# A change to a kernel

A Trainium2 kernel in raw Bass. Each change is traced through the code before it is run; then its result is given, and at the end why.

## The inputs

From the reference program:

~~~python
D_MODEL = 1024
BATCH = 1
SEQ = 512
DEPTH = 2
MLSTM_HEADS = 4
MLSTM_DH = 64
MLSTM_CHUNK = 64
CONV_K = 4
HGRN_HEADS = 4
HGRN_DK = 64
HGRN_DV = 64
HGRN_CHUNK = 32
SWA_Q_HEADS = 8
SWA_KV_HEADS = 2
SWA_DH = 64
WINDOW = 128
ROPE_THETA = 500000.0
ROT_DIM = SWA_DH // 4
D_FF = 4 * D_MODEL
PLE_DIM = 256
EPS = 1e-6
MLSTM_W = MLSTM_HEADS * MLSTM_DH
HGRN_KW = HGRN_HEADS * HGRN_DK
HGRN_VW = HGRN_HEADS * HGRN_DV
SWA_QW = SWA_Q_HEADS * SWA_DH
SWA_KVW = SWA_KV_HEADS * SWA_DH
MIX_W = MLSTM_W + HGRN_VW + SWA_QW
IN_SPLITS = (MLSTM_W, MLSTM_W, MLSTM_W, MLSTM_W, MLSTM_HEADS, MLSTM_HEADS,
             HGRN_KW, HGRN_KW, HGRN_VW, HGRN_VW, SWA_QW, SWA_KVW, SWA_KVW)
IN_W = 4 * MLSTM_W + 2 * MLSTM_HEADS + 2 * HGRN_KW + 2 * HGRN_VW + SWA_QW + 2 * SWA_KVW
N_MIXERS = 3
NORM_EPS = 1e-6
BLOCK = 128
NEG_INF = -1e30
SWA_HEADS = 16
SWA_KV_HEADS_2 = 4
SWA_HEAD_DIM = D_MODEL // SWA_HEADS
SWA_GROUP = SWA_HEADS // SWA_KV_HEADS_2
SWA_WINDOW = 128
RWKV_HEAD_DIM = 64
def setup_inputs(seed=0):
    out = dict(first_inputs(seed))
    for name, value in second_inputs(seed + 1).items():
        if name != "x":
            out[name + "_2"] = value
    return out
def setup_inputs(seed=0):
    import zlib
    import numpy as np
    out = dict(_drawn_inputs(seed))
    spreads = {}
    factors = {'mlstm_conv_b': 6.212,
     'mlstm_norm_g': 3.077,
     'hgrn_lb_logits': 8.0,
     'hgrn_norm_g': 2.853,
     'swa_q_norm_g': 8.0,
     'swa_k_norm_g': 8.0,
     'swa_sinks': 43.776,
     'ple_norm_g': 6.588,
     'ffn_conv_b_2': 5.32,
     'swa_q_gain_2': 8.0,
     'swa_k_gain_2': 8.0,
     'swa_sinks_2': 8.0,
     'rwkv_w1_2': 4.353,
     'rwkv_w2_2': 4.658,
     'rwkv_lnx_w_2': 4.765,
     'rwkv_lnx_b_2': 44.607}
    for name, (base, spread) in spreads.items():
        noise = np.random.default_rng([zlib.crc32(name.encode()), seed]).standard_normal(out[name].shape)
        drawn = base * np.exp(spread * noise) if base else spread * noise
        out[name] = jnp.asarray(drawn.astype(out[name].dtype))
    for name, factor in factors.items():
        out[name] = (out[name] * factor).astype(out[name].dtype)
    return out
~~~

## The kernel

This version passes the check below. Parts that the changes do not touch are left out, as marked.

~~~python
import math
from contextlib import ExitStack, contextmanager
import numpy as np
import concourse.bass as bass
from concourse import mybir
F32 = mybir.dt.float32
F32R = mybir.dt.float32r
I32 = mybir.dt.int32
ALU = mybir.AluOpType
ACT = mybir.ActivationFunctionType
AX_X = mybir.AxisListType.X
P = 128
S = 512
NT = S // P
# ... lines 15 to 18 left out
HD = 64
# ... lines 20 to 28 left out
RW_CHUNK = 64
# ... lines 30 to 37 left out
def columns(*named):
    at, places = 0, {}
    for name, width in named:
        places[name] = at
        at += width
    return places, at
# ... lines 44 to 46 left out
V2, V2_W = columns(("tok_g", DT), ("ch_g", DT), ("conv_w", 3 * 2 * GT), ("conv_b", 2 * GT))
VS, VS_W = columns(("q_g", 1), ("k_g", 1), ("sinks", 16))
# ... lines 49 to 61 stand in the diff
    c[:, CONSTS["ident"]:CONSTS["ident"] + P] = i == j
    c[:, CONSTS["ones"]:CONSTS["ones"] + P] = 1.0
# ... lines 64 to 72 left out
    for row in range(8):
        k, head = row // 2, row % 2
        c[head * HD:(head + 1) * HD, CONSTS["rows_in"] + k * 8 + row] = 1.0
        at = CONSTS["rows_out"] + k * P + head * HD
# ... lines 77 to 80 left out
        for part in range(3):
            m[32 * part + h, MASKS["pick"] + h * P:MASKS["pick"] + (h + 1) * P] = 1.0
        m[h, MASKS["groups"] + 32 * h:MASKS["groups"] + 32 * (h + 1)] = 1.0
        at = (h // 2) * P
# ... lines 85 to 90 left out
        w, at = 1 << (n - 1), MASKS["levels"] + n * HG_W
# ... lines 92 to 95 left out
    r = np.zeros((P, RMASKS_W), np.float32)
    i, j = i % RW_CHUNK, np.arange(HD)[None, :]
    def table(name, ones, level=0):
        r[:, RMASKS[name] + level * HD:RMASKS[name] + (level + 1) * HD] = ones
# ... lines 100 to 109 stand in the diff
@contextmanager
def stage(nc, name, *signals):
    with ExitStack() as held:
        sems, numbers = {}, []
        for signal in signals:
            word, _, count = signal.partition("*")
            made = [held.enter_context(nc.semaphore(f"{name}_{word}{j}", num=FIRST_SEMAPHORE + len(numbers) + j)) for j in range(int(count or 1))]
            numbers += [s.num for s in made]
            sems[word] = made if count else made[0]
        block = held.enter_context(ExitStack())
        yield block.enter_context(nc.Block(no_gpsimd_drain=True)), sems
        block.close()
        nc.all_engine_barrier(sems_to_clear=range(min(numbers), max(numbers) + 1))
def spread(ap, n):
    return ap.unsqueeze(1).broadcast_to([ap.shape[0], n, ap.shape[1]])
def load(nc, name, pairs):
    with stage(nc, name, "loaded") as (block, s):
        @block.sync
        def _(sp):
            for dst, src in pairs:
                sp.dma_start(dst, src).then_inc(s["loaded"], 16)
            sp.wait_ge(s["loaded"], 16 * len(pairs))
def two_views(nc, held, name, shape):
    whole = held.enter_context(nc.sbuf_tensor(name, shape, F32))
    at = nc.sbuf_base - 4 * int(np.prod(shape[1:]))
# ... lines 135 to 149 left out
    for part in (high, mid, low):
# ... lines 151 to 155 left out
def band_attention(nc, name, m, f, dst):
    q, k_dup, v_tok, sinks, pairs, reach = f.q, f.k_dup, f.v_tok, f.sinks, f.pairs, (-1, 0, 1)
# ... lines 158 to 164 left out
    with ExitStack() as tmp:
        def sb(name_, shape, dtype=F32):
            return tmp.enter_context(nc.sbuf_tensor(f"{name}_{name_}", shape, dtype))
# ... lines 168 to 194 left out
        with stage(nc, name, "parts_ready", "scored", "max_ready", "scaled_max", "neg_ready", "sink_in", "exp_ready",
                   "den_ready", "rec_ready", "scaled", "turned*2", "pt_ready*2", "summed", "out") as (block, s):
            @block.vector
            def _(dve):
# ... lines 199 to 222 left out
            def _(act):
# ... lines 224 to 235 left out
                def take(n):
# ... lines 237 to 254 left out
            def _(pe):
                pe.wait_ge(s["parts_ready"], 2)
                def scores(n):
# ... lines 258 to 263 left out
                    for slot in range(slots):
                        for y in range(2):
                            lo = y * HD
                            mm = nc.tensor.matmul(scores_of(n)[:, y, slot, :], q[lo:lo + HD, q_tile(n, slot), b * P:(b + 1) * P],
                                                  k_dup[lo:lo + HD, g, (h + 2 * slot) // 4, t[0] * P:(t[-1] + 1) * P], start=False, stop=True,
                                                  skip_group_check=True)
# ... lines 270 to 280 left out
                def outputs(n):
# ... lines 282 to 285 left out
                    for slot in range(slots):
                        to = q_tile(n, slot)
# ... lines 288 to 303 left out
class Weave:
    def __init__(self, *programs):
        self.waiting = [(next(program), n, program) for n, program in enumerate(programs)]
    def until(self, last):
        while self.waiting:
# ... lines 309 to 311 left out
            _, n, program = self.waiting.pop(0)
# ... lines 313 to 661 left out
class Attended:
# ... lines 663 to 665 left out
    pairs = 2
# ... lines 667 to 820 left out
def mixers(nc, m, f, dst, table=None):
# ... lines 822 to 829 left out
    with ExitStack() as tmp, stage(nc, f"mixers{f.layer}", *signals) as (block, s):
        def sb(name, shape, dtype=F32):
            return tmp.enter_context(nc.sbuf_tensor(f"mix{f.layer}_{name}", shape, dtype))
# ... lines 833 to 835 left out
        def const(name, at, n=P):
# ... lines 837 to 984 left out
        A, packed = sb("A", [P, 2, 2 * NT, P]), sb("packed", [P, 2, 2 * NT, HG_W])
# ... lines 986 to 1313 left out
    def __init__(self, weights, base, tiles, ks, rhs, arrived, parts=1, after_first=None, on_act=None, on_dve=None, on_pool=None, last=0, in_step=False, urgent=False):
        self.weights, self.base, self.tiles, self.ks, self.parts = weights, base, tiles, ks, parts
# ... lines 1316 to 1329 left out
    bank, wait_free = Linear.bank, Linear.wait_free
class Weights:
    def __init__(self, nc, held, name, ks):
        def sb(what, shape, dtype):
            return held.enter_context(nc.sbuf_tensor(f"{name}_{what}", shape, dtype))
# ... lines 1335 to 1339 left out
def chain(nc, name, m, w, linears, signals, act_first=None, dve_first=None, pool_first=None, sp_first=None, sp_last=None, behind=None, sp_behind=None, banks=BANKS, warming=0, sp_second=None):
# ... lines 1341 to 1354 left out
        lin, t, part = slots[n]
# ... lines 1356 to 1365 left out
    with stage(nc, name, f"loaded*{RING}", "w_hi_ready", "w_lo_ready", "slots_used", "small_done", f"bank_free*{banks}", *signals) as (block, s):
# ... lines 1367 to 1469 left out
        def _(pool):
# ... lines 1471 to 1551 left out
def added_to_x(nc, m, weights, base, ks, source, then=None, parts=1, in_step=False):
# ... lines 1553 to 1581 left out
def squared_relu_mlp(nc, m, a, layer, normed, then, hidden, post):
# ... lines 1583 to 1585 left out
    for n in range(2):
# ... lines 1587 to 1608 left out
        after = {0: post.sums} if n == 0 else None
# ... lines 1610 to 1744 left out
def first_and_second_block(nc, m, a, y, tiles, more_tables, vec_swa):
    with ExitStack() as held:
        def sb(name, shape, dtype=F32):
            return held.enter_context(nc.sbuf_tensor(f"first_{name}", shape, dtype))
# ... lines 1749 to 1751 left out
        m.masks = sb("masks", [P, MASKS_W])
# ... lines 1753 to 1841 left out
    linears, at = [], 0
    for n, tiles in enumerate(FFN_PARTS):
        count = 2 * tiles
        def weight(tap, t, at=at):
            return vec[:, V2["conv_w"] + tap * 2 * GT + 2 * at + t:V2["conv_w"] + tap * 2 * GT + 2 * at + t + 1]
        def bias(t, at=at):
            return vec[:, V2["conv_b"] + 2 * at + t:V2["conv_b"] + 2 * at + t + 1]
        def on_dve(dve, s, lin, t, at=at, count=count, weight=weight, n=n):
# ... lines 1850 to 1869 left out
        def on_act(act, s, lin, t, at=at, count=count, weight=weight, bias=bias, n=n):
# ... lines 1871 to 1886 left out
        def on_pool(pool, s, lin, t, at=at, count=count):
# ... lines 1888 to 1898 left out
def out_and_ffn(nc, m, a, name, w_out, vec, layer, out_t=None, inputs=None):
    with ExitStack() as own:
        def sb(what, shape, dtype):
            return own.enter_context(nc.sbuf_tensor(f"{name}_{what}", shape, dtype))
# ... lines 1903 to 1927 left out
class WkvInputs:
    OUT = 4
    def __init__(self, nc, m, a, w, own, inputs, hid, parts, acc):
# ... lines 1931 to 1937 left out
        self.table = own.enter_context(nc.sbuf_tensor("wkv_table", [P, 1], F32))
# ... lines 1939 to 1945 left out
        second = [hid[:, k, :] for k in range(2 * DT)]
        third = [hid[:, 2 * DT + k, :] for k in range(DT)] + [m.x_parts[:, k, :] for k in range(DT)]
        self.homes = {"r": first, "w": second, "k": third, "a": first, "v": second, "g": third}
        self.order = ["r", "w", "k", "a", "v", "g"]
# ... lines 1950 to 1961 left out
        at = [0, 0, 2, 4, 6, 8, 10, 13, 16]
# ... lines 1963 to 2141 left out
        down.on_act, down.on_dve, down.on_pool, down.last = on_act, on_dve, on_pool, 1
SUMMED, FRONT, MIDDLE, SEED, MERGE, APPLY = 0, 3, 19, 25, 29, 69
# ... lines 2144 to 2149 stand in the diff
        for tt in range(2):
            order.append((tt, level, False))
            if level:
                order.append((2 + tt, level - 1, True))
# ... lines 2154 to 2160 stand in the diff
            return tmp.enter_context(nc.sbuf_tensor(f"heads_{name}", shape, F32))
        L = m.sq
        t8 = m.x
        masks = sb("masks", [P, RMASKS_W])
# ... lines 2165 to 2168 left out
        A = sb("A", [P, 2, S])
        R = sb("R", [P, 2, 2, S])
        BK = sb("BK", [P, 2, 2, 2, S])
        M0 = sb("M0", [P, NT, 4, HD])
# ... lines 2173 to 2176 left out
        U = sb("U", [P, 2, NT, 4, HD])
        X = sb("X", [P, NT, 4, HD])
# ... lines 2179 to 2184 stand in the diff
        grown = sb("grown", [P, 2, HD])
        y = sb("y", [P, S])
# ... lines 2187 to 2190 left out
            return vec[:, VR[name] + c:VR[name] + c + 1]
        def turned(ap, d):
# ... lines 2193 to 2198 stand in the diff
            return slice(i * HD, (i + n) * HD)
        def half(hh):
# ... lines 2201 to 2203 left out
        def by_chunk(row):
            return row[:].rearrange("p (t u n) -> p u t n", t=NT, u=2)
# ... lines 2206 to 2218 stand in the diff
                   "bw_taken", "y_ready", "y_sums", "centred", "squared", "var_sums", "tail_root", "tail_inverse", "scaled", "shifted", "gated") as (block, s):
            @block.sync
            def _(sp):
                def fetch(w, c):
                    sp.dma_start(L[:, w, :], keep[w][c]).then_inc(s["loaded"][w], 16)
                for c in range(DT):
# ... lines 2225 to 2238 left out
                    if c == 0:
                        sp.dma_start(masks[:], a["rmasks"]).then_inc(s["masks_in"], 16)
                    if c >= 1:
                        sp.wait_ge(s["r_ready"], 2 * c)
                        sp.wait_ge(s["bonus_in"], c)
# ... lines 2244 to 2264 left out
            def _(pe):
# ... lines 2266 to 2292 left out
                def gram_r(c, t):
                    if t == 0:
                        pe.wait_ge(s["u0_taken"], 2 * c + 2)
                        pe.wait_ge(s["r_ready"], 2 * c + 2)
                    else:
                        pe.wait_ge(s["mr_ready"], 4 * c + t)
                    for d in range(2):
                        for k in range(2):
                            for hh, u in diagonals():
                                lo, at = half(hh), packed(2 * t + u)
                                mm = nc.tensor.matmul(m.ps[half(u), 2 + hh, packed(2 * d + k)], BK[lo, c % 2, k, d, at], R[lo, c % 2, d, at],
                                                      start=True, stop=True, skip_group_check=True)
                    mm.then_inc(s["gram_r"], 1)
                def gram_a(c, t):
                    if t == 0:
# ... lines 2308 to 2314 stand in the diff
                        for d in range(2):
                            for hh, u in diagonals():
                                lo, at = half(hh), packed(2 * t + u)
                                lhsT, rhs = (A[lo, d, at], BK[lo, c % 2, 0, d, at]) if k == 0 else (BK[lo, c % 2, 1, d, at], A[lo, d, at])
# ... lines 2319 to 2324 stand in the diff
                        pe.wait_ge(s["loaded"][V_], 16 * (c + 1))
                        pe.wait_ge(s["v_turned"], c + 1)
# ... lines 2327 to 2330 left out
                    elif n >= 2:
                        pe.wait_ge(s["turned_taken"], 8 * c + n - 1)
# ... lines 2333 to 2335 left out
                    mm.then_inc(s["turned"], 1)
                def mean_sums(c, main):
                    pe.wait_ge(s["y_ready"], c + 1)
                    if main:
                        pe.wait_ge(s["turned_taken"], 8 * (c + 2) + 8)
                    nc.tensor.matmul(m.ps[:, 0, :], m.head_ones, y[:], start=True, stop=True).then_inc(s["y_sums"], 1)
                def kk_sums(c):
                    pe.wait_ge(s["squares_ready"], c + 1)
                    if c >= 1:
                        pe.wait_ge(s["turned_taken"], 8 * c)
                    nc.tensor.matmul(m.ps[:, 1, :], m.head_ones, t8[:, KK, :], start=True, stop=True).then_inc(s["kk_sums"], 1)
                def bonus_sums(c):
                    pe.wait_ge(s["bonus_in"], c + 1)
                    pe.wait_ge(s["ma_ready"], 8 * c + 8)
# ... lines 2350 to 2353 left out
                def seed(c, t):
# ... lines 2355 to 2359 left out
                    nc.tensor.matmul(m.ps[:, 2 + t, packed(0, 4)], m.ident, flat(XT[:, t, :, :]), start=True, stop=True).then_inc(s["seeded"], 1)
                def inner(c, t, level):
                    u = unit(c, t, level)
                    pe.wait_ge(s["nm_ready"], u + 1)
                    if level == 0 and t == 0:
                        if c >= 2:
                            pe.wait_ge(s["tail_root"], c - 1)
                        else:
                            pe.wait_ge(s["turned_taken"], 8 * c + 8)
                    elif level == 0 and t == 1:
                        if c + 1 < DT:
                            pe.wait_ge(s["root_ready"], c + 2)
                        else:
                            pe.wait_ge(s["turned_taken"], 8 * c + 8)
                    else:
                        pe.wait_ge(s["inner_taken"], u - 1)
                    if level >= 1:
                        pe.wait_ge(s["xt_taken"], unit(c, t, level - 1) + 1)
                    for i in range(4):
                        for chunk in (half(0), half(1)):
                            mm = nc.tensor.matmul(m.ps[chunk, t % 2, packed(i)], NM[chunk, u % PARTS_AHEAD, i, :], XT[chunk, t, i, :],
                                                  start=True, stop=True, skip_group_check=True)
                    mm.then_inc(s["inner_ready"], 1)
                def outer(c, t, level):
                    u = unit(c, t, level)
# ... lines 2385 to 2391 stand in the diff
                            mm = nc.tensor.matmul(m.ps[chunk, 2 + t, packed(i)], X[chunk, t, i, :], T1[chunk, t % 2, i, :],
                                                  start=False, stop=True, skip_group_check=True)
# ... lines 2394 to 2399 left out
                def zv(c, pair):
                    if c >= 1:
                        pe.wait_ge(s["mr_ready"], 4 * c)
                    pe.wait_ge(s["ma_ready"], 8 * c + 8)
                    pe.wait_ge(s["turned_taken"], 8 * c + 8)
                    for t, inst, d, e, at in each(pair):
                        for chunk in (half(0), half(1)):
                            mm = nc.tensor.matmul(m.ps[chunk, 2 + pair, at:at + HD], M2[chunk, t, inst, :], tok[chunk, c % 2, d, t, KIND_V, e],
# ... lines 2408 to 2414 stand in the diff
                                                  start=True, stop=True, skip_group_check=True)
                    mm.then_inc(s["wt_ready"], 1)
# ... lines 2417 to 2452 left out
                def scan_beat(c, k):
                    if not 0 <= c < DT:
                        return
                    if k in STEP_AT:
                        from_state(c, STEP_AT[k])
                    if k in UPDATE_AT:
                        update(c, UPDATE_AT[k])
                pe.wait_ge(s["set_up"], 2)
                for i in iterations:
                    main, old, oldest, new = 0 <= i < DT, 0 <= i - 1 < DT, 0 <= i - 2 < DT, i + 1 < DT
                    for part in range(3):
                        if oldest:
# ... lines 2465 to 2493 stand in the diff
                    for t in range(NT):
# ... lines 2495 to 2506 stand in the diff
                                work(i, pair)
                            scan_beat(i - 1, APPLY + 2 * n + pair)
            @block.scalar
            def _(act):
                def turned_taken(c, n):
                    d, t = n // NT, n % NT
                    act.wait_ge(s["turned"], 8 * c + n + 1)
# ... lines 2514 to 2519 stand in the diff
                    if u >= 2:
                        act.wait_ge(s["outer_ready"], u - 1)
                    nc.scalar.activation(flat(T1[:, t % 2, :, :]), m.ps[:, t % 2, packed(0, 4)], ACT.Copy).then_inc(s["inner_taken"], 1)
                def xt_taken(c, t, level):
                    act.wait_ge(s["outer_ready"], unit(c, t, level) + 1)
                    nc.scalar.activation(flat(XT[:, t, :, :]), m.ps[:, 2 + t, packed(0, 4)], ACT.Copy).then_inc(s["xt_taken"], 1)
# ... lines 2526 to 2537 left out
                def scan_beat(c, k):
                    if not 0 <= c < DT:
                        return
                    if k in STEP_AT and STEP_AT[k] < 2 * NT - 1:
                        n = STEP_AT[k]
                        for d in range(2):
                            act.wait_ge(s["state_ready"][d], 7 * c + n)
                            nc.scalar.activation(grown[:, d, :], state[:, n - 1, d, :], ACT.Copy, scale=p_end[:, c % 2, n % 2, n // 2, d:d + 1]).then_inc(s["grown"][d], 1)
# ... lines 2546 to 2559 left out
                def scale_beat(c, k):
# ... lines 2561 to 2587 left out
                for i in iterations:
                    main = 0 <= i < DT
                    def beats(k):
                        scan_beat(i - 1, k)
                        tail_beat(i - 2, k)
                        scale_beat(i + 1, k)
                    for k in range(FRONT):
                        beats(k)
                    for t in range(NT):
                        beats(FRONT + 4 * t)
                        beats(FRONT + 4 * t + 1)
                        for n in range(2):
# ... lines 2600 to 2605 stand in the diff
                        if main:
                            zv_taken(i, pair)
# ... lines 2608 to 2619 stand in the diff
                                work(i, pair)
# ... lines 2621 to 2635 stand in the diff
                def scale_beat(c, k):
                    if c >= DT:
                        return
                    if k in (30, 33):
                        d = (k - 30) // 3
                        pool.wait_ge(s["sums_ready"], 2 * c + d + 1)
                        if c >= 1:
                            pool.wait_ge(s["a_ready"], 2 * c)
                        nc.gpsimd.tensor_tensor(t8[:, PM + d, :], t8[:, GS + d, :], turned(L[:, SW + d, :], d), ALU.subtract).then_inc(s["prev_ready"], 1)
                    if k in (36, 38):
                        d = (k - 36) // 2
                        pool.wait_ge(s["factor_ready"], 2 * c + d + 1)
                        pool.wait_ge(s["loaded"][K_], 16 * (c + 1))
                        nc.gpsimd.tensor_tensor(t8[:, KD + d, :], t8[:, KD + d, :], L[:, K_, :], ALU.mult).then_inc(s["kd_ready"], 1)
                    if k in (40, 42):
                        d = (k - 40) // 2
                        pool.wait_ge(s["kk_ready"], c + 1)
                        nc.gpsimd.tensor_tensor(L[:, AA + d, :], t8[:, KK, :], L[:, AA + d, :], ALU.mult).then_inc(s["b_ready"], 1)
                    if k == 44:
                        pool.wait_ge(s["kd_ready"], 2 * c + 2)
                        nc.gpsimd.tensor_tensor(m.h[:, c, :], t8[:, KD, :], t8[:, KD + 1, :], ALU.add).then_inc(s["kd_summed"], 1)
# ... lines 2657 to 2676 stand in the diff
                    dve.wait_ge(s["masks_in"], 16)
                    dve.wait_ge(s["gram_r"], 4 * c + t + 1)
                    if c >= 1 and t == 0:
                        dve.wait_ge(s["summed"], 2 * c)
                    into = MR[:, t, :, :, :].rearrange("p (h d) k n -> p h (d k) n", h=2)
                    scores = m.ps[:, 2:4, packed(0, 4)].rearrange("p h (k n) -> p h k n", k=4)
                    over = spread(mask("upto"), 8).rearrange("p (h k) n -> p h k n", h=2)
                    nc.vector.tensor_tensor(into, scores, over, ALU.mult).then_inc(s["mr_ready"], 1)
                def ma(c, t):
                    dve.wait_ge(s["masks_in"], 16)
# ... lines 2687 to 2698 stand in the diff
                def x_turned(c, t, level):
                    dve.wait_ge(s["xt_taken"], unit(c, t, level) + 1)
                    nc.vector.transpose(flat(X[:, t, :, :]), flat(XT[:, t, :, :])).then_inc(s["x_turned"], 1)
                def bonus(c):
                    dve.wait_ge(s["bonus_sums"], c + 1)
                    nc.vector.tensor_tensor(m.h[:, c, :], m.ps[:, 4, :], L[:, V_, :], ALU.mult).then_inc(s["bonus_ready"], 1)
                def scan_beat(c, k):
                    if not 0 <= c < DT:
                        return
                    if k in STEP_AT:
                        n = STEP_AT[k]
                        t, on = n // 2, half(n % 2)
                        dve.wait_ge(s["from_state"], 7 * c + n)
                        u = U[on, c % 2, t, :, :].rearrange("p (d h) e -> p h d e", h=2)
                        product = m.ps[on, 6:8, packed(2, 2)].rearrange("p h (d e) -> p h d e", d=2)
                        nc.vector.tensor_tensor(u, product, u, ALU.add).then_inc(s["u_ready"], 1)
                    if k in UPDATE_AT:
                        n = UPDATE_AT[k]
                        t, u = n // 2, n % 2
                        if n == 0:
                            dve.wait_ge(s["ends_ready"], 2 * c + 2)
                        dve.wait_ge(s["update_ready"], 7 * c + n + 1)
                        for d in range(2):
                            if n >= 1:
                                dve.wait_ge(s["grown"][d], 6 * c + n)
                            end = p_end[:, c % 2, u, t, d:d + 1]
                            product = m.ps[:, 7, packed(d)]
                            if n == 0:
                                nc.vector.tensor_scalar(state[:, n, d, :], product, end, None, ALU.mult).then_inc(s["state_ready"][d], 1)
                            else:
                                nc.vector.scalar_tensor_tensor(out=state[:, n, d, :], in0=product, scalar=end, in1=grown[:, d, :],
                                                               op0=ALU.mult, op1=ALU.add).then_inc(s["state_ready"][d], 1)
                def tail_beat(c, k):
# ... lines 2732 to 2741 left out
                    if k in (30, 34):
                        dve.wait_ge(s["tail_root"], c + 1)
                        part = slice((k - 30) * S // 8, (k - 26) * S // 8)
# ... lines 2745 to 2755 left out
                def r_late(c, d):
                    dve.wait_ge(s["loaded"][R_], 16 * (c + 1))
                    dve.wait_ge(s["exps_ready"], 6 * c + 6)
                    if c >= 2:
                        dve.wait_ge(s["summed"], 2 * (c - 1))
                    nc.vector.tensor_tensor(R[:, c % 2, d, :], turned(L[:, R_, :], d), t8[:, GS + d, :], ALU.mult).then_inc(s["r_ready"], 1)
                def bonus_in(c):
                    dve.wait_ge(s["kd_summed"], c + 1)
                    dve.wait_ge(s["loaded"][R_], 16 * (c + 1))
                    nc.vector.scalar_tensor_tensor(out=m.h[:, c, :], in0=m.h[:, c, :], scalar=param("r_k", c), in1=L[:, R_, :],
                                                   op0=ALU.mult, op1=ALU.mult).then_inc(s["bonus_in"], 1)
                def scale_beat(c, k):
# ... lines 2768 to 2783 left out
                    if k in (28, 31):
                        dve.wait_ge(s["floored"], c + 1)
                        part = slice((k - 28) * S // 6, (k - 25) * S // 6)
# ... lines 2787 to 2799 left out
                    if k in (51, 53):
                        d = (k - 51) // 2
                        dve.wait_ge(s["kd_ready"], 2 * c + 2)
                        if c >= 2:
                            dve.wait_ge(s["gram_r"], 4 * (c - 1))
                        nc.vector.tensor_tensor(BK[:, b, 1, d, :], turned(t8[:, KD + d, :], d), EN[:, d, :], ALU.mult).then_inc(s["bk_ready"], 1)
                    if k in (55, 57):
                        d = (k - 55) // 2
                        dve.wait_ge(s["b_ready"], 2 * c + d + 1)
                        nc.vector.tensor_tensor(BK[:, b, 0, d, :], turned(L[:, AA + d, :], d), EN[:, d, :], ALU.mult).then_inc(s["bk_ready"], 1)
# ... lines 2810 to 2816 left out
                for i in iterations:
                    main, old = 0 <= i < DT, 0 <= i - 1 < DT
                    def beats(k):
                        scan_beat(i - 1, k)
                        tail_beat(i - 2, k)
                        scale_beat(i + 1, k)
# ... lines 2823 to 2853 stand in the diff
    keep = [nc.dram_tensor(f"rwkv_keep{w}", (DT, P, S), F32).ap() for w in range(8)]
    x_kept = nc.dram_tensor("heads_x", (P, DT, S), F32).ap()
# ... lines 2856 to 2858 left out
def lay_out_second(q):
# ... lines 2860 to 2862 left out
    def paired(v):
        return v.reshape(-1, 2, GT, P).transpose(0, 2, 1, 3).reshape(-1, 2 * FFN)
    def each(w, ks):
        return np.concatenate([weight_slots(w[l], ks) for l in range(w.shape[0])])
    a["w_ffn_up"] = each(up, DT)
    at = 0
# ... lines 2869 to 2888 left out
        for at, what in ((V2["tok_g"], q["norm_tok"][l]), (V2["ch_g"], q["norm_ch"][l]), (V2["conv_w"], paired(q["ffn_conv_w"][l])),
                         (V2["conv_b"], paired(q["ffn_conv_b"][l]))):
# ... lines 2891 to 2899 left out
    for at, what in ((VR["mu"], q["rwkv_mu"][0]), (VR["w0"], q["rwkv_w0"][0]), (VR["a0"], q["rwkv_a0"][0]), (VR["k_k"], q["rwkv_k_k"][0]),
                     (VR["k_a"], q["rwkv_k_a"][0]), (VR["r_k"], q["rwkv_r_k"][0]), (VR["ln_w"], q["rwkv_lnx_w"][0]), (VR["ln_b"], q["rwkv_lnx_b"][0])):
# ... lines 2902 to 2911 left out
def build(nc, a, out_t):
    with ExitStack() as held:
        def sb(name, shape):
            return held.enter_context(nc.sbuf_tensor(name, shape, F32))
# ... lines 2916 to 2924 left out
        m.ps = held.enter_context(nc.psum_tensor("ps", [P, 8, S], F32))
# ... lines 2926 to 2932 left out
        own = sb("vec_swa", [P, VS_W])
# ... lines 2934 to 2971 left out
        return np.concatenate([weight_slots(w[l], ks) for l in range(w.shape[0])])
# ... lines 2973 to 2983 left out
        for at, what in ((V1["in_g"], q["in_norm_g"][l]), (V1["b_in"], b_in[l][keep]), (V1["m_g"], q["mlstm_norm_g"][l]),
                         (V1["h_g"], q["hgrn_norm_g"][l]), (V1["conv_w"], q["mlstm_conv_w"][l]), (V1["conv_b"], q["mlstm_conv_b"][l]),
                         (V1["mlp_g"], q["mlp_norm_g"][l]), (V1["ple_g"], q["ple_norm_g"][l]), (V1["post_g"], q["ple_post_norm_g"][l]),
                         (V1["lb"], q["hgrn_lb_logits"])):
# ... lines 2988 to 3013 left out
~~~

## The check

Each version is built for the chip and then run in the instruction-level simulator with its race detector on. The run must end, and the outputs must be finite and agree with the reference within bounds. A version can fail by a data race, a semaphore race, a deadlock, NaN or inf, wrong values, a read of memory that it has not written, or a refusal by the build. The simulator fills memory that was never written with NaN and refuses most reads of bytes that still belong to an earlier tile. The race detector takes semaphore waits and drains, with what follows from them, as order. Queue order serves between TensorE's matmuls and transposes, except in the row-tile case below; on another engine it does not order a compute instruction's write after an earlier compute instruction's read, whatever the distance. It also counts as data races, when nothing orders them, two engines on one PSUM bank and 32-partition quadrant, reads included; two matmuls from different row tiles of one tiling mode into one bank and quadrant; and two Pool instructions in which different Q7 cores both read or both write the same 16 partitions, the cores being counted from each operand's start partition. A wait on an engine's compute instruction covers its earlier compute instructions. Most reads of SBUF or PSUM bytes last written under another tensor's name are refused, padding included.

## Change 1, to the kernel above

~~~diff
--- before.py
+++ after.py
@@ -49,13 +49,14 @@
 VR, VR_W = columns(("mu", 6 * DT), ("w0", 2 * DT), ("a0", 2 * DT), ("k_k", DT), ("k_a", DT), ("r_k", DT),
                    ("ln_w", DT), ("ln_b", DT))
 HG_LEVELS, HG_W, HG_PACKED = 7, 32, 6
-RW_LEVELS = 5
+RW_BASE = 8
+RW_LEVELS = 3
 CONSTS, CONSTS_W = columns(("ident", P), ("ones", P), ("head_ones", P), ("rot", P), ("inv_freq", 1),
                            ("rows_in", 4 * 8), ("rows_out", 4 * P))
 MASKS, MASKS_W = columns(("causal", P), ("levels", HG_PACKED * HG_W), ("pick", 4 * P), ("groups", P), ("sums", 2 * P), ("back", 2 * P))
 BANDS1_W = 2 * P
 BANDS2_W = 3 * P
-RMASKS, RMASKS_W = columns(("after", HD), ("before", HD), ("upto", HD), ("pair", HD), ("eye", HD), ("merge", RW_LEVELS * HD))
+RMASKS, RMASKS_W = columns(("after", HD), ("before", HD), ("upto", HD), ("own", HD), ("eye", RW_BASE), ("merge", RW_LEVELS * HD), ("take", RW_BASE * P), ("row", RW_BASE * P))
 def constants():
     i, j = np.arange(P)[:, None], np.arange(P)[None, :]
     c = np.zeros((P, CONSTS_W), np.float32)
@@ -100,10 +101,15 @@
     table("after", i > j)
     table("before", i < j)
     table("upto", i <= j)
-    table("pair", (i // 2 == j // 2) & (i > j))
-    table("eye", i == j)
+    table("own", i // RW_BASE == j // RW_BASE)
+    r[:, RMASKS["eye"]:RMASKS["eye"] + RW_BASE] = (i % RW_BASE == j)[:, :RW_BASE]
+    row, to = np.arange(P)[:, None], np.arange(P)[None, :]
+    for b in range(RW_BASE):
+        at = b * P
+        r[:, RMASKS["take"] + at:RMASKS["take"] + at + P] = (row == to) & (row % RW_CHUNK // RW_BASE == b)
+        r[:, RMASKS["row"] + at:RMASKS["row"] + at + P] = (row // RW_BASE == to // RW_BASE) & (row % RW_BASE == b)
     for level in range(RW_LEVELS):
-        w = 2 << level
+        w = RW_BASE << level
         same = i // (2 * w) == j // (2 * w)
         table("merge", same & (i % (2 * w) >= w) & (j % (2 * w) < w), level)
     return {"consts": c, "masks": m, "bands1": b1, "bands2": b2, "rmasks": r}
@@ -2144,6 +2150,7 @@
 STEP_AT = {9: 1, 16: 2, 24: 3, 32: 4, 41: 5, 50: 6, 59: 7}
 UPDATE_AT = {5: 0, 12: 1, 20: 2, 27: 3, 36: 4, 45: 5, 54: 6}
 PARTS_AHEAD, PARTS_EARLY = 8, 6
+UNITS, TURNS, ROWS = 4 * RW_LEVELS, 4 * (RW_LEVELS - 1), RW_BASE - 2
 def merge_order():
     order = []
     for level in range(RW_LEVELS):
@@ -2154,7 +2161,8 @@
         for tt in range(2):
             order += [(tt, level, True), (2 + tt, level, False)]
     order += [(2, RW_LEVELS - 1, True), (3, RW_LEVELS - 1, True)]
-    return [(MERGE + n, *block) for n, block in enumerate(order)]
+    beats = APPLY - MERGE
+    return [(range(MERGE + beats * n // len(order), MERGE + beats * (n + 1) // len(order)), *block) for n, block in enumerate(order)]
 def rwkv_heads(nc, m, a, vec, keep, x_kept):
     with ExitStack() as tmp:
         def sb(name, shape):
@@ -2179,6 +2187,9 @@
         XT = sb("XT", [P, NT, 4, HD])
         T1 = sb("T1", [P, 2, 4, HD])
         NM = sb("NM", [P, PARTS_AHEAD, 4, HD])
+        N8 = sb("N8", [P, 4 * NT, RW_BASE])
+        X8 = sb("X8", [P, 4 * NT, RW_BASE])
+        terms = sb("terms", [P, 4 * NT, RW_BASE])
         EN = sb("EN", [P, 2, S])
         p_end = sb("p_end", [P, 2, 2, NT, 2])
         state = sb("state", [P, 2 * NT - 1, 2, HD])
@@ -2193,6 +2204,12 @@
             return ap if d == 0 else ap[:, ::-1]
         def mask(name, level=0):
             return masks[:, RMASKS[name] + level * HD:RMASKS[name] + (level + 1) * HD]
+        def square_of(name, n):
+            return masks[:, RMASKS[name] + n * P:RMASKS[name] + (n + 1) * P]
+        def base_scores():
+            return m.ps[:, 6, packed(4, 2)].rearrange("p (i n) -> p i n", i=4 * NT)
+        def base_row(n):
+            return m.ps[:, 6, packed(6, 2)][:, 0:4 * NT * n].rearrange("p (i n) -> p i n", i=4 * NT)
         def flat(ap):
             return ap.rearrange("p i n -> p (i n)")
         def packed(i, n=1):
@@ -2206,13 +2223,13 @@
         def sums(d):
             return m.ps[:, 0:2, packed(4 * d, 4)].rearrange("p u (t n) -> p u t n", t=NT)
         def unit(c, t, level):
-            return 20 * c + 4 * level + t
+            return UNITS * c + 4 * level + t
         iterations = range(-1, DT + 2)
         with stage(nc, "heads", "restart_in", "masks_in", "x_back", f"loaded*8", "set_up",
                    "kr_ready", "squares_ready", "kk_sums", "root_ready", "floored", "inverted", "kk_ready", "sums_ready", "prev_ready",
                    "exps_ready", "factor_ready", "kd_ready", "kd_summed", "b_ready", "r_ready", "a_ready", "bk_ready", "ends_ready",
                    "bonus_in", "bonus_sums", "bonus_ready", "v_turned",
-                   "turned", "turned_taken", "gram_a", "ma_ready", "paired", "x0_ready", "x0t_ready", "seeded", "nm_ready",
+                   "turned", "turned_taken", "gram_a", "ma_ready", "base_out", "base_taken", "first_terms", "row_out", "row_terms", "row_added", "x0_ready", "x0t_ready", "seeded", "nm_ready",
                    "inner_ready", "inner_taken", "outer_ready", "xt_taken", "x_turned", "zv_ready", "zv_taken", "wt_ready", "wt_taken",
                    "u0_ready", "u0_taken", "gram_r", "mr_ready",
                    "from_state", "u_ready", "carried", "update_ready", "grown*2", "state_ready*2", "summed",
@@ -2308,7 +2325,7 @@
                         pe.wait_ge(s["a_ready"], 2 * c + 2)
                         pe.wait_ge(s["bk_ready"], 4 * c + 4)
                         if c >= 1:
-                            pe.wait_ge(s["xt_taken"], 20 * c)
+                            pe.wait_ge(s["xt_taken"], UNITS * c)
                     else:
                         pe.wait_ge(s["ma_ready"], 8 * c + 2 * t)
                     for k in range(2):
@@ -2319,6 +2336,18 @@
                                 mm = nc.tensor.matmul(m.ps[half(u), 4 + hh, packed(2 * k + d)], lhsT, rhs, start=True, stop=True,
                                                       skip_group_check=True)
                     mm.then_inc(s["gram_a"], 1)
+                def base_out(c):
+                    pe.wait_ge(s["ma_ready"], 8 * c + 8)
+                    for b in range(RW_BASE):
+                        own = M0[:, :, :, b * RW_BASE:(b + 1) * RW_BASE].rearrange("p t i n -> p (t i) n")
+                        mm = nc.tensor.matmul(base_scores(), square_of("take", b), own, start=b == 0, stop=b == RW_BASE - 1, skip_group_check=True)
+                    mm.then_inc(s["base_out"], 1)
+                def row_out(c, n):
+                    if n == 1:
+                        pe.wait_ge(s["first_terms"], c + 1)
+                    else:
+                        pe.wait_ge(s["row_added"], ROWS * c + n - 1)
+                    nc.tensor.matmul(base_row(n), square_of("row", n), X8[:, :, 0:n], start=True, stop=True, skip_group_check=True).then_inc(s["row_out"], 1)
                 def turn(c, n):
                     d, t = n // NT, n % NT
                     if n == 0:
@@ -2385,7 +2414,7 @@
                     if level == 0:
                         pe.wait_ge(s["x0_ready"], 4 * c + t + 1)
                     else:
-                        pe.wait_ge(s["x_turned"], 16 * c + 4 * (level - 1) + t + 1)
+                        pe.wait_ge(s["x_turned"], TURNS * c + 4 * (level - 1) + t + 1)
                     pe.wait_ge(s["inner_taken"], u + 1)
                     for i in range(4):
                         for chunk in (half(0), half(1)):
@@ -2408,7 +2437,7 @@
                                                   start=True, stop=True, skip_group_check=True)
                     mm.then_inc(s["zv_ready"], 1)
                 def wt(c, pair):
-                    pe.wait_ge(s["xt_taken"], 20 * c + 20)
+                    pe.wait_ge(s["xt_taken"], UNITS * (c + 1))
                     for t, inst, d, e, _ in each(pair):
                         for u in range(2):
                             mm = nc.tensor.matmul(m.ps[e, u, packed(2 * t + d)], tok[half(u), c % 2, d, t, KIND_A, e], XT[half(u), t, inst, :],
@@ -2465,29 +2494,45 @@
                             sum_outputs(i - 2, part)
                         scan_beat(i - 1, SUMMED + part)
                     for t in range(NT):
-                        if old:
-                            gram_r(i - 1, t)
-                        scan_beat(i - 1, FRONT + 4 * t)
                         if main:
                             gram_a(i, t)
+                        scan_beat(i - 1, FRONT + 4 * t)
                         scan_beat(i - 1, FRONT + 4 * t + 1)
                         for n in range(2):
                             if main:
                                 turn(i, 2 * t + n)
                             scan_beat(i - 1, FRONT + 4 * t + 2 + n)
+                    if old:
+                        gram_r(i - 1, 0)
+                    if main:
+                        base_out(i)
+                    if old:
+                        gram_r(i - 1, 1)
                     if oldest:
                         mean_sums(i - 2, main)
                     scan_beat(i - 1, MIDDLE)
+                    if main:
+                        row_out(i, 1)
+                    if old:
+                        gram_r(i - 1, 2)
                     if new:
                         kk_sums(i + 1)
                     scan_beat(i - 1, MIDDLE + 1)
+                    if main:
+                        row_out(i, 2)
+                    if old:
+                        gram_r(i - 1, 3)
                     for pair in range(2):
                         if main:
+                            row_out(i, 3 + pair)
                             zv(i, pair)
                         scan_beat(i - 1, MIDDLE + 2 + pair)
                     if main:
+                        row_out(i, 5)
                         bonus_sums(i)
                     scan_beat(i - 1, MIDDLE + 4)
+                    if main:
+                        row_out(i, 6)
                     if oldest:
                         var_sums(i - 2)
                     scan_beat(i - 1, MIDDLE + 5)
@@ -2495,12 +2540,13 @@
                         if main:
                             seed(i, t)
                         scan_beat(i - 1, SEED + t)
-                    for k, t, level, second in merge_order():
+                    for ks, t, level, second in merge_order():
                         if main and second:
                             outer(i, t, level)
                         elif main:
                             inner(i, t, level)
-                        scan_beat(i - 1, k)
+                        for k in ks:
+                            scan_beat(i - 1, k)
                     for n, work in enumerate((wt, u0)):
                         for pair in range(2):
                             if main:
@@ -2514,6 +2560,9 @@
                     if c >= 2 and n == 0:
                         act.wait_ge(s["summed"], 2 * (c - 1))
                     nc.scalar.activation(flat(tok[:, c % 2, d, t, :, :]), m.ps[:, n % 2, :], ACT.Copy).then_inc(s["turned_taken"], 1)
+                def base_taken(c):
+                    act.wait_ge(s["base_out"], c + 1)
+                    nc.scalar.activation(N8[:], base_scores(), ACT.Copy).then_inc(s["base_taken"], 1)
                 def inner_taken(c, t, level):
                     u = unit(c, t, level)
                     act.wait_ge(s["inner_ready"], u + 1)
@@ -2600,6 +2649,8 @@
                             if main:
                                 turned_taken(i, 2 * t + n)
                             beats(FRONT + 4 * t + 2 + n)
+                    if main:
+                        base_taken(i)
                     beats(MIDDLE)
                     beats(MIDDLE + 1)
                     for pair in range(2):
@@ -2608,12 +2659,13 @@
                         beats(MIDDLE + 2 + pair)
                     for k in range(MIDDLE + 4, MERGE):
                         beats(k)
-                    for k, t, level, second in merge_order():
+                    for ks, t, level, second in merge_order():
                         if main and second:
                             xt_taken(i, t, level)
                         elif main:
                             inner_taken(i, t, level)
-                        beats(k)
+                        for k in ks:
+                            beats(k)
                     for n, work in enumerate((wt_taken, u0_taken)):
                         for pair in range(2):
                             if main:
@@ -2621,15 +2673,16 @@
                             beats(APPLY + 2 * n + pair)
             @block.gpsimd
             def _(pool):
-                def pairs(c, t):
+                def x0(c, t):
+                    pool.wait_ge(s["row_added"], ROWS * (c + 1))
+                    blocks = [P, 4, RW_BASE, RW_BASE]
+                    solved = X8[:, 4 * t:4 * t + 4, :].unsqueeze(2).broadcast_to(blocks)
+                    own = mask("own").rearrange("p (b n) -> p b n", b=RW_BASE).unsqueeze(1).broadcast_to(blocks)
+                    nc.gpsimd.tensor_tensor(X[:, t, :, :].rearrange("p i (b n) -> p i b n", b=RW_BASE), solved, own, ALU.mult).then_inc(s["x0_ready"], 1)
+                def part(c, t, level):
+                    u = unit(c, t, level)
                     pool.wait_ge(s["masks_in"], 16)
                     pool.wait_ge(s["ma_ready"], 8 * c + 2 * t + 1)
-                    nc.gpsimd.tensor_tensor(X[:, t, :, :], M0[:, t, :, :], spread(mask("pair"), 4), ALU.mult).then_inc(s["paired"], 1)
-                def x0(c, t):
-                    pool.wait_ge(s["paired"], 4 * c + t + 1)
-                    nc.gpsimd.tensor_tensor(X[:, t, :, :], X[:, t, :, :], spread(mask("eye"), 4), ALU.add).then_inc(s["x0_ready"], 1)
-                def part(c, t, level):
-                    u = unit(c, t, level)
                     if u >= PARTS_AHEAD:
                         pool.wait_ge(s["inner_ready"], u - PARTS_AHEAD + 1)
                     nc.gpsimd.tensor_tensor(NM[:, u % PARTS_AHEAD, :, :], M0[:, t, :, :], spread(mask("merge", level), 4), ALU.mult).then_inc(s["nm_ready"], 1)
@@ -2657,20 +2710,20 @@
                 pool.wait_ge(s["set_up"], 2)
                 for i in iterations:
                     main = 0 <= i < DT
-                    for t in range(NT):
-                        if main:
-                            pairs(i, t)
-                            x0(i, t)
                     parts = [(t, level) for _, t, level, second in merge_order() if not second]
                     for t, level in parts[:PARTS_EARLY]:
                         if main:
                             part(i, t, level)
+                    for t in range(NT):
+                        if main:
+                            x0(i, t)
                     parts = iter(parts[PARTS_EARLY:])
-                    for k, _, _, second in merge_order():
+                    for ks, _, _, second in merge_order():
                         more = None if second else next(parts, None)
                         if main and more:
                             part(i, *more)
-                        scale_beat(i + 1, k)
+                        for k in ks:
+                            scale_beat(i + 1, k)
             @block.vector
             def _(dve):
                 def mr(c, t):
@@ -2687,12 +2740,25 @@
                     dve.wait_ge(s["gram_a"], 4 * c + t + 1)
                     if c >= 1 and t == 0:
                         dve.wait_ge(s["u0_ready"], 2 * c)
-                        dve.wait_ge(s["nm_ready"], 20 * c)
+                        dve.wait_ge(s["nm_ready"], UNITS * c)
                     for k, (into, name) in enumerate(((M0, "after"), (M2, "before"))):
                         scores = m.ps[:, 4:6, packed(2 * k, 2)].rearrange("p h (d n) -> p h d n", d=2)
                         over = spread(mask(name), 4).rearrange("p (h d) n -> p h d n", h=2)
                         dst = into[:, t, :, :].rearrange("p (h d) n -> p h d n", h=2)
                         nc.vector.tensor_tensor(dst, scores, over, ALU.mult).then_inc(s["ma_ready"], 1)
+                def first_terms(c):
+                    dve.wait_ge(s["base_out"], c + 1)
+                    eye = spread(masks[:, RMASKS["eye"]:RMASKS["eye"] + RW_BASE], 4 * NT)
+                    nc.vector.tensor_tensor(X8[:], base_scores(), eye, ALU.add).then_inc(s["first_terms"], 1)
+                def row(c, n):
+                    if n == 1:
+                        dve.wait_ge(s["base_taken"], c + 1)
+                        dve.wait_ge(s["first_terms"], c + 1)
+                    dve.wait_ge(s["row_out"], ROWS * c + n)
+                    factor = N8[:, :, n:n + 1].broadcast_to([P, 4 * NT, n])
+                    nc.vector.tensor_tensor(terms[:, :, 0:n], base_row(n), factor, ALU.mult).then_inc(s["row_terms"], 1)
+                    dve.wait_ge(s["row_terms"], ROWS * c + n)
+                    nc.vector.tensor_tensor(X8[:, :, 0:n], X8[:, :, 0:n], terms[:, :, 0:n], ALU.add).then_inc(s["row_added"], 1)
                 def x0t(c, t):
                     dve.wait_ge(s["x0_ready"], 4 * c + t + 1)
                     nc.vector.transpose(flat(XT[:, t, :, :]), flat(X[:, t, :, :])).then_inc(s["x0t_ready"], 1)
@@ -2823,31 +2889,51 @@
                     for k in range(FRONT):
                         beats(k)
                     for t in range(NT):
-                        if old:
-                            mr(i - 1, t)
-                        beats(FRONT + 4 * t)
                         if main:
                             ma(i, t)
-                        beats(FRONT + 4 * t + 1)
-                        beats(FRONT + 4 * t + 2)
-                        if main and t >= 1:
-                            x0t(i, t - 1)
-                        beats(FRONT + 4 * t + 3)
-                    for k in range(MIDDLE, MERGE):
-                        if main and k == MIDDLE:
-                            r_late(i, 0)
-                        if main and k == MIDDLE + 1:
-                            bonus_in(i)
-                        if main and k == MIDDLE + 2:
-                            x0t(i, NT - 1)
+                        for k in range(FRONT + 4 * t, FRONT + 4 * t + 4):
+                            beats(k)
+                    if old:
+                        mr(i - 1, 0)
+                    if main:
+                        first_terms(i)
+                    if old:
+                        mr(i - 1, 1)
+                    if main:
+                        r_late(i, 0)
+                    beats(MIDDLE)
+                    if main:
+                        row(i, 1)
+                    if old:
+                        mr(i - 1, 2)
+                    if main:
+                        bonus_in(i)
+                    beats(MIDDLE + 1)
+                    if main:
+                        row(i, 2)
+                    if old:
+                        mr(i - 1, 3)
+                    for pair in range(2):
+                        if main:
+                            row(i, 3 + pair)
+                        if main and pair == 0:
                             r_late(i, 1)
-                        if main and k == MIDDLE + 4:
-                            bonus(i)
-                        beats(k)
-                    for k, t, level, second in merge_order():
+                        beats(MIDDLE + 2 + pair)
+                    if main:
+                        row(i, 5)
+                        row(i, 6)
+                        bonus(i)
+                    beats(MIDDLE + 4)
+                    beats(MIDDLE + 5)
+                    for t in range(NT):
+                        if main:
+                            x0t(i, t)
+                        beats(SEED + t)
+                    for ks, t, level, second in merge_order():
                         if main and second and level < RW_LEVELS - 1:
                             x_turned(i, t, level)
-                        beats(k)
+                        for k in ks:
+                            beats(k)
                     for k in range(APPLY, APPLY + 4):
                         beats(k)
 def third_block(nc, m, a, vec, mix, out_t):
~~~

### Trace

1. Hunks in order.
- Constants: `RW_BASE = 8`, `RW_LEVELS` 5 to 3; rmasks lose "pair", gain "own", an 8-wide "eye", and 8 x 128 columns each of "take" and "row".
- Mask tables are built for these; merge widths become 8, 16, 32.
- `UNITS` = 12, `TURNS` = 8, `ROWS` = 6; `merge_order` returns ranges of beats.
- SBUF: `N8`, `X8`, `terms`, each [128, 16, 8]. PSUM: `base_scores()` is bank 6 columns 256:384, `base_row(n)` starts at bank 6 column 384.
- Semaphores: "paired" goes; base_out, base_taken, first_terms, row_out, row_terms, row_added come.
- PE: `base_out`, `row_out`; `gram_r` moves later.
- ACT: `base_taken`. Pool: `pairs` goes, `x0` rewritten, early parts now before `x0`. DVE: `first_terms`, `row`; `mr`, `x0t`, `r_late`, `bonus_in`, `bonus` move.

2. Does the arithmetic hold? For b, "take" keeps only partitions whose block within the 64-row chunk is b, so eight accumulating matmuls (start at b = 0) gather each diagonal 8 x 8 block of `M0` into [128, 16, 8]. `X8` starts as N + I. For n = 1, `base_row(1)` gives row 1 of the block, columns 0:1, and `X8[:, :, 0:1] += N8[:, :, 1] * row`. At n = 3, columns 0:3 grow by N[:, 3] times row 3. At n = 6, only row 7 changes. Column n itself already holds N[:, n] from the start. That is forward substitution for the inverse of I - N, complete after six rows. The merge levels 8, 16, 32 then cover a 64-row chunk.

3. Do shapes fit? `base_scores` is 16 x 8 = 128 columns, `base_row(6)` 96 columns from 384, both inside 512. `[P, 4, 8, 8]` operands in `x0` are SBUF, so Pool may read them. `X8[:, :, 0:n]` starts at partition 0 with whole-row dim 0. Legal for each engine. SBUF growth is 3 x 512 bytes, plus masks: -64 (pair) + 64 (own) - 56 (eye) - 128 (merge) + 2048 = 1864 columns, 7456 bytes; 8992 bytes in all. The total cannot be formed from printed lines.

4. Do the unit counts match? `merge_order` issues firsts as t = 0, 1, 2, 3 within each level, giving units 4 * level + t up to 11; seconds follow in the same order. 24 entries spread over 40 beats from 29 to 68, every beat visited once. `xt_taken` reaches 12(c + 1) per trip, as `wt` asks. `x_turned` is issued for levels 0 and 1, 8 per trip, matching `TURNS`. No count is off.

5. Can the new chain deadlock? Trip i = 0: DVE issues four `ma`, giving `ma_ready` 8; PE `base_out` waits for 8 and passes; ACT `base_taken` waits for 1; DVE `first_terms` waits for 1; PE `row_out(0, 1)` waits `first_terms` 1; DVE `row(0, 1)` waits base_taken 1, first_terms 1, row_out 1. Row n = 2 waits row_added 1. `bonus_in` precedes row 2 on DVE and `bonus_sums` sits between `row_out` 5 and 6; DVE does rows 5 and 6 before `bonus`. Pool's `x0` waits for `row_added` 6, with the early parts (u = 0..5) ahead and needing only `ma_ready`. In a middle trip, c = 3, `row_out` 2 waits 6 * 3 + 1 = 19, and the last, c = 7 if DT is 8, ends at 48. The printed waits contain no cycle.

6. Are the SBUF reads ordered? `N8` is written by ACT and read in `row` after `base_taken`. For the next trip's overwrite, `base_out` waits for `ma_ready` 8c + 8, whose increments follow the preceding trip's rows on DVE, and a wait on an engine's compute instruction covers its earlier compute instructions. `terms` is rewritten in row n + 1 after waiting `row_out` n + 1, which waited on `row_added` n, covering the read. The `X8` write at c + 1 follows Pool's reads through the `x0_ready` wait in `x0t`. These close.

7. Who touches bank 6 once `base_out` completes? ACT does `act.wait_ge(s["base_out"], c + 1)` and reads `base_scores()` into `N8`. DVE does `dve.wait_ge(s["base_out"], c + 1)` and reads the same `base_scores()` in `first_terms`. Both reads cover bank 6, partitions 0 to 127. Is one held behind the other? `base_taken` waits only for base_out; before it, ACT ran `turned_taken(i, 7)` and beats to 18, which cannot depend on `first_terms`, a later DVE instruction than anything PE needed for `turned`. On DVE the wait for `base_taken` stands in `row(c, 1)`, after `first_terms`, not before it. At i = 0 no `mr` intervenes (`old` is false), so DVE goes straight from its beats to `first_terms`. Nothing orders the pair. The Trainium skill's PSUM page says two engines on one bank and quadrant collide even when both are reading, and that ScalarE with VectorE reads raised the error on hardware. This is a failure at c = 0.

8. Does PE also reach the bank too early? `row_out(c, 1)` waits `first_terms` c + 1 alone and writes bank 6 from column 384. ACT may still be in `base_taken` on the same bank. Columns differ, but the PSUM rule is by bank and quadrant, so this is a second unordered pair, at c = 0 as well.

9. Does the scan share the bank? The DVE step reads `m.ps[on, 6:8, packed(2, 2)]`. Step 2 is beat 16, which DVE issues after `ma(i, 3)` at beat 15. PE's `base_out` waits only for `ma_ready` 8c + 8, reached before that read. Between them PE runs `gram_r(i - 1, 0)`, waiting `u0_taken` and `r_ready`, both from the preceding trip. The wait on `u_ready` for the update comes at beat 20, after `base_out`, as far as the schedule shows; the bodies of `from_state` and `update` are left out. From i = 1, this is another likely overlap on partitions 0 to 63. It is weaker than step 7, since hidden lines take part.

10. Weighing: arithmetic, counts and SBUF order hold, and no deadlock appears. SBUF space stays an open, smaller risk. The unordered ACT and DVE reads of bank 6 in the first trip rest on printed lines and hold on every schedule, and `row_out(0, 1)` against `base_taken` follows immediately. The forecast is a data race by PSUM bank conflict.

Verdict before the run: it fails with a data race (chance of passing: 6 in 100).

### Result

The version failed with a data race.

~~~text
PsumBankConflict: PSUM bank conflict (core 0): Activation READ(ps) and the earlier DVE READ(ps) both use PSUM bank 6, partitions 0-31, and nothing orders them: the earlier instruction is DVE instruction #1795 and engine Activation is only synchronized with DVE instructions through #1794.
Prior Instruction I-28236 : DVE TensorTensor wait:S[heads_base_out0]>=1 out=[dt.float32@heads_X8_set:[[128, 128], [1, 128]]] in=[dt.float32@ps_set+3328:[[4096, 128], [1, 128]], dt.float32@heads_masks_set+256:[[2504, 128], [0, 16], [1, 8]]] op=AluOpType.add  update:S[heads_first_terms0]++1
Current Instruction I-26503 : ACT Activation wait:S[heads_base_out0]>=1 out=[dt.float32@heads_N8_set:[[128, 128], [1, 128]]] in=[dt.float32@ps_set+3328:[[4096, 128], [1, 128]], 0, 1, 0] func=ActivationFunctionType.Copy  update:S[heads_base_taken0]++1
~~~

## Trying a fix

Step 7 names the pair: ACT's N8 copy and DVE #1795, both behind heads_base_out0 >= 1, on bank 6. first_terms must wait for base_taken, which also closes step 8. Step 9's read needs u_ready; likely from_state(3) against row 6's read needs row_terms.

~~~diff
--- before.py
+++ after.py
@@ -2339,4 +2339,6 @@
                 def base_out(c):
                     pe.wait_ge(s["ma_ready"], 8 * c + 8)
+                    if c >= 1:
+                        pe.wait_ge(s["u_ready"], 7 * (c - 1) + 2)
                     for b in range(RW_BASE):
                         own = M0[:, :, :, b * RW_BASE:(b + 1) * RW_BASE].rearrange("p t i n -> p (t i) n")
@@ -2536,4 +2538,6 @@
                     if oldest:
                         var_sums(i - 2)
+                    if main:
+                        pe.wait_ge(s["row_terms"], ROWS * (i + 1))
                     scan_beat(i - 1, MIDDLE + 5)
                     for t in range(NT):
@@ -2748,5 +2752,5 @@
                         nc.vector.tensor_tensor(dst, scores, over, ALU.mult).then_inc(s["ma_ready"], 1)
                 def first_terms(c):
-                    dve.wait_ge(s["base_out"], c + 1)
+                    dve.wait_ge(s["base_taken"], c + 1)
                     eye = spread(masks[:, RMASKS["eye"]:RMASKS["eye"] + RW_BASE], 4 * NT)
                     nc.vector.tensor_tensor(X8[:], base_scores(), eye, ALU.add).then_inc(s["first_terms"], 1)
~~~

ACT reads first, DVE second, and row_out follows first_terms. Step 2 of the preceding trip gives u_ready 7 * (c - 1) + 2 at DVE beat 16, before first_terms; row 6 gives row_terms 6 * (i + 1) before DVE reaches beat 24. PE has issued what both need, so no cycle shows. The left-out users of bank 6, the moved gram_a and numerical bounds remain risks; a pass is somewhat more likely than not. Chance of passing: 72 in 100.

The patched version passed the check.

The pass confirms the three waits together: ACT reads bank 6, then DVE, then PE writes it. The fault is cured and all of the change is kept; the patched version was not run on a chip. It gives up overlap of the two reads. The `u_ready` and `row_terms` waits were not tested alone, and the `row_terms` wait rests on a guess at the left-out `from_state`. The `base_taken` wait in `row(c, 1)` is now redundant.

## Why change 1 failed

One PSUM bank and 32-partition quadrant serves one engine at a time, reads included; the rule stands in the check and on the Trainium skill's PSUM page. The change adds both reads, each behind `base_out` alone, and no wait orders one behind the other.

A run on a chip could go wrong: that page measured ScalarE and VectorE reads overlapping on one bank, with `PSUM_COLLISION` and mostly wrong data. One semaphore releases both reads, so overlap is likely; this kernel on a chip is not run.

The trace in hindsight. The forecast of the trace was right, and step 7 decided it.

Step 5 has a small false statement: the early parts are "needing only `ma_ready`", but `part` also waits for `masks_in`, 16. Its no-cycle conclusion is unaffected. The counts of 1864 mask columns, 8992 bytes, 19 and 48 recompute.

Step 8's second pair, `row_out` against `base_taken`, is ordered in the patched version through `first_terms`. Step 9 rested on left-out `from_state` and `update` bodies; no run reported its bank 6 overlap, and the patched version orders it by a wait, so the overlap is neither shown nor excluded. The failing version was built and ran to the race, which settles step 3's open space sum. The patched version's pass supports the arithmetic of step 2, the merge counts of step 4 and the absence of a deadlock.

To carry over. When a change adds a PSUM result that two engines consume after the same semaphore, check that one read waits for the other, because two reads of one bank and quadrant conflict too. A wait placed after the second read does not order it.
